# A change to a kernel

A Trainium2 kernel in Tile. Each change is traced through the code before it is run; then its result is given, and at the end why.

## The inputs

From the reference program:

~~~python
D_MODEL = 1024
BATCH = 1
SEQ = 1024
DEPTH = 1
DEC_BATCH = 8
DEC_SEQ = 8
PAST_LEN = 8192
PAGE_SIZE = 128
D_MIX = 2 * D_MODEL
D_M = D_MIX // 2
D_H = D_MIX - D_M
M_HEADS = 4
M_DV = D_M // M_HEADS
M_DK = M_DV // 2
CONV_W = 4
H_HEADS = 8
H_DK = D_H // H_HEADS
H_DV = D_H // H_HEADS
CHUNK = 64
EPS = 1e-6
SPLITS = (D_M, D_M, D_M, D_H, D_H, D_H, D_H)
N_IN = sum(SPLITS)
GATE_IN = 2 * M_HEADS * M_DK + D_M
kernel_name = "hybrid_mlstm_hgrn2_step"
_first_inputs = setup_inputs
_narrow_inputs = setup_inputs
~~~

The reference program's inputs, by name, type and shape:

~~~text
x_prompt: float32 [1, 1024, 1024]
x_sample: float32 [8, 8, 1024]
state_mlstm_conv: float32 [1, 8, 3, 1024]
state_mlstm_C: float32 [1, 8, 4, 128, 256]
state_mlstm_n: float32 [1, 8, 4, 128]
state_mlstm_m: float32 [1, 8, 4]
state_hgrn_S: float32 [1, 8, 8, 128, 128]
g_norm: float32 [1, 1024]
w_in: float32 [1, 1024, 7168]
conv_w: float32 [1, 4, 1024]
conv_b: float32 [1, 1024]
w_q: float32 [1, 4, 256, 128]
w_k: float32 [1, 4, 256, 128]
w_v: float32 [1, 4, 256, 256]
w_gate: float32 [1, 2048, 8]
b_gate: float32 [1, 8]
m_ln: float32 [1, 4, 256]
m_skip: float32 [1, 1024]
lb_param: float32 [2, 1024]
h_norm: float32 [1, 8, 128]
w_out: float32 [1, 2048, 1024]
g_final: float32 [1024]
~~~

## The kernel

This version passes the check below. Parts that the changes do not touch are left out, as marked.

~~~python
from contextlib import ExitStack
from itertools import islice
import numpy as np
import concourse.bass as bass
import concourse.tile as tile
from concourse import mybir
from concourse._compat import with_exitstack
F32 = mybir.dt.float32
F32R = mybir.dt.float32r
U8 = mybir.dt.uint8
AF = mybir.ActivationFunctionType
ALU = mybir.AluOpType
P = 128
DM = 1024
T = 1088
TP = 1024
NB = 8
CH = [(0, 384), (384, 384), (768, 320)]
U = 1152
VW = 258
HU = 576
# ... lines 22 to 25 left out
def hybrid_step(
    ctx: ExitStack,
    tc: tile.TileContext,
    x_prompt, x_sample, st_conv, st_C, st_n, st_m, st_S, g_norm, w_in, conv_w, conv_b,
    w_q, w_k, w_v, w_gate, b_gate, m_ln, m_skip, lb_param, h_norm, w_out, g_final,
    c_f32, c_mask,
    o_yp, o_ys, o_pconv, o_pC, o_pn, o_pm, o_pS, o_sconv, o_sC, o_sn, o_sm, o_sS,
):
    nc = tc.nc
    V, S, G, PE = nc.vector, nc.scalar, nc.gpsimd, nc.tensor
    ctx.enter_context(nc.allow_low_precision("exact float32 splits"))
    cp = ctx.enter_context(tc.tile_pool(name="cp", bufs=1))
    xp = ctx.enter_context(tc.tile_pool(name="xp", bufs=1))
    wp = ctx.enter_context(tc.tile_pool(name="wp", bufs=2))
    up = ctx.enter_context(tc.tile_pool(name="up", bufs=NUNIT))
    hp = ctx.enter_context(tc.tile_pool(name="hp", bufs=6))
    sp = ctx.enter_context(tc.tile_pool(name="sp", bufs=4))
    pm = ctx.enter_context(tc.tile_pool(name="pm", bufs=3, space=bass.MemoryType.PSUM))
    pl = ctx.enter_context(tc.tile_pool(name="pl", bufs=2, space=bass.MemoryType.PSUM))
    po = ctx.enter_context(tc.tile_pool(name="po", bufs=3, space=bass.MemoryType.PSUM))
    dp = ctx.enter_context(tc.tile_pool(name="dp", bufs=1, space=bass.MemoryType.DRAM))
    cnt = [0]
    def nm(s):
        cnt[0] += 1
        return f"{s}_{cnt[0]}"
    def unit(s="u", dt=F32):
        return up.tile([P, U], dt, tag="u", name=nm(s))
    def half(s="h", dt=F32):
        return hp.tile([P, HU], dt, tag="h", name=nm(s))
    def small(w, s="s", bufs=4):
        return sp.tile([P, w], F32, tag=f"{s}{w}", name=nm(s), bufs=bufs)
    def ps_mm():
        return pm.tile([P, 512], F32, tag="mm", name=nm("mm"))
    def ps_lv():
        return pl.tile([P, 512], F32, tag="lv", name=nm("lv"))
    def ps_o():
        return po.tile([P, 512], F32, tag="o", name=nm("o"))
    def f32(ap):
        return ap.bitcast(F32)
    def ordered(*ops):
        last = None
        for op in ops:
            if last is None:
                last = op()
            else:
                with tc.issue_after(getattr(last, "ins", last)):
                    last = op()
        return last
    def mm3(out, lhs, rhs, first, last):
        (lh, ll), (rh, rl) = lhs, rhs
        PE.matmul(out, lhsT=lh, rhs=rh, start=first, stop=False)
        PE.matmul(out, lhsT=lh, rhs=rl, start=False, stop=False)
        PE.matmul(out, lhsT=ll, rhs=rh, start=False, stop=last)
    def burst(mms, ready):
        for out, lhsT, rhs, start, stop in mms:
            i = PE.matmul(out, lhsT=lhsT, rhs=rhs, start=start, stop=stop)
            i = getattr(i, "ins", i)
            for r in ready:
                tc.add_manual_dep(i, getattr(r, "ins", r).name, mybir.DependencyInfo(
                    mybir.DependencyClass.NoSync, mybir.DependencyReason.DATA), reason="one run")
# ... lines 86 to 92 left out
    ident = fo["ident"]
# ... lines 94 to 110 left out
    def w_load(key, src):
        raw = wp.tile([P, 1024], F32, tag="wraw", bufs=3, name=nm("wraw"))
        wq[key] = raw
        return nc.sync.dma_start(out=raw.rearrange("p (k c) -> p k c", c=src.shape[-1]), in_=src)
    def w_split(key):
        raw = wq[key]
        hi = wp.tile([P, 1024], F32R, tag="whi", name=nm("whi"))
        lo = wp.tile([P, 1024], F32R, tag="wlo", name=nm("wlo"))
        wq[key] = (hi.rearrange("p (k c) -> p k c", c=P), lo.rearrange("p (k c) -> p k c", c=P))
        return S.copy(hi, raw), G.tensor_tensor(lo, raw, f32(hi), op=ALU.subtract)
    blocks = []
    for ft in range(8):
        blocks.append(("xm", ft))
    jobs = [("H", 0), ("M", 0), ("H", 1), ("M", 1), ("H", 2), ("M", 2), ("H", 3), ("M", 3),
            ("H", 4), ("H", 5), ("H", 6), ("H", 7)]
    for kind, h in jobs:
        if kind == "H":
            blocks += [("f", h), ("q", h), ("i", h), ("z", h)]
        else:
            blocks += [("om", 2 * h), ("om", 2 * h + 1), ("zm", 2 * h), ("zm", 2 * h + 1)]
    boff = {"xm": 0, "zm": 1024, "om": 2048, "f": 3072, "q": 4096, "i": 5120, "z": 6144}
    bidx = {b: i for i, b in enumerate(blocks)}
# ... lines 133 to 140 left out
    gB = unit("gB")
    xs = []
    def ntok(t):
        return P if t < 8 else 64
    def x_load(t):
        n = P if t < 8 else 64
        xt = unit("x")
        xs.append(xt)
        src = x_prompt[0, t * P:(t + 1) * P, :] if t < 8 else x_sample.rearrange("b t d -> (b t) d")
        return nc.sync.dma_start(out=xt[:n, :DM], in_=src)
    ordered(lambda: x_load(0), lambda: nc.sync.dma_start(out=CF, in_=c_f32),
            lambda: nc.sync.dma_start(out=gB[:, :DM], in_=g_norm.to_broadcast([P, DM])), lambda: x_load(1), lambda: x_load(2),
# ... lines 153 to 157 left out
    def rstd_of(ss, n, w, inv):
        G.tensor_scalar(ss[:n, :w], ss[:n, :w], scalar1=inv, scalar2=EPS, op0=ALU.mult, op1=ALU.add)
        return G.tensor_tensor(ss[:n, :w], ss[:n, :w], mhalf[:n, :w], op=ALU.pow)
    XH = xp.tile([P, 8 * T], F32R, name="XH")
    XL = xp.tile([P, 8 * T], F32R, name="XL")
# ... lines 163 to 166 left out
    def inorder(ins):
        i = getattr(ins, "ins", ins)
# ... lines 169 to 174 left out
    def x_norm(t):
        n = ntok(t)
        sq = xn[t] = unit("xsq")
        ss = small(1, "ss")
        inorder(S.activation(sq[:n, :DM], xs[t][:n, :DM], AF.Square, accum_out=ss[:n, :]))
        inorder(rstd_of(ss, n, 1, 1.0 / DM))
        inorder(V.scalar_tensor_tensor(sq[:n, :DM], xs[t][:n, :DM], ss[:n, :], gB[:n, :DM],
                                       op0=ALU.mult, op1=ALU.mult))
    def x_split(t):
        n = ntok(t)
        sq = xn.pop(t)
        c = min(t // 3, 2)
        o = t * P - CH[c][0]
        for kk in range(2):
            pt = ps_o() if kk else ps_lv()
            for k in range(4):
                kx = kk * 4 + k
                PE.transpose(pt[:, k * n:(k + 1) * n], sq[:n, kx * P:(kx + 1) * P], ident[:n, :n])
            pv = pt[:, :4 * n].rearrange("p (k c) -> p k c", c=n)
            hi = xchunk(XH, c)[:, kk * 4:kk * 4 + 4, o:o + n]
            lo = xchunk(XL, c)[:, kk * 4:kk * 4 + 4, o:o + n]
            inorder(S.copy(hi, pv))
            inorder(V.tensor_tensor(lo, pv, f32(hi), op=ALU.subtract))
# ... lines 198 to 201 left out
    for i in range(2):
        for ins in blk_split(i):
            inorder(ins)
# ... lines 205 to 213 left out
    def cost(n, cols):
        return n * (cols / 2.4 + 13.5) / 1000
    def in_block(*items):
        ws = []
        for kind, j, evac in items:
            i = bidx[(kind, j)]
            if i > 1 or len(items) == 1:
                if ("w", i) in wq and not isinstance(wq[("w", i)], tuple):
                    blk_split(i)
            ws.append(i)
        for i in ws:
            blk_load(i + 2)
        nxt = ws[-1] + 1
        if len(items) == 1:
            blk_split(nxt)
        for c, (t0, n) in enumerate(CH):
            xh, xl = xchunk(XH, c), xchunk(XL, c)
            for (kind, j, evac), i in zip(items, ws):
                wh, wl = wq[("w", i)]
                ps = ps_mm()
                for k in range(8):
                    mm3(ps[:, :n], (wh[:, k, :], wl[:, k, :]), (xh[:, k, :], xl[:, k, :]), k == 0, k == 7)
                    if k % 2 and k < 7:
                        yield cost(6, n)
                evac(c, t0, n, ps)
                yield cost(6, n)
    def twice(ap):
        return ap.rearrange("p (g d r) -> p g d r", g=2, r=32)
    def once(ap):
        return ap.rearrange("p (g r) -> p g r", g=2).unsqueeze(2).to_broadcast([P, 2, 2, 32])
# ... lines 244 to 252 left out
    pt = ps_o()
    PE.transpose(pt[:, :NPAR], PR[:NPAR, :], ident[:NPAR, :NPAR])
    V.tensor_copy(PAR, pt[:, :NPAR])
# ... lines 256 to 267 left out
    V.tensor_tensor(lbm, lbe[:, 0:8], lbe[:, 8:16], op=ALU.add)
    V.reciprocal(lbm, lbm)
    V.tensor_tensor(LB, lbe[:, 0:8], lbm, op=ALU.mult)
    V.tensor_scalar(OML, LB, scalar1=-1.0, scalar2=1.0, op0=ALU.mult, op1=ALU.add)
    NEW = cp.tile([P, 36], F32, name="NEW")
    NT_ = cp.tile([P, 32], F32, name="NT_")
    NTv = NT_.rearrange("p (b h) -> p h b", h=4)
    hist = unit("hist")
    nc.sync.dma_start(out=hist[:24, :DM], in_=st_conv[0].rearrange("b j d -> (b j) d"))
    nc.sync.dma_start(out=hist[:32, DM:U], in_=st_n[0].rearrange("b h k -> (b h) k"))
    FR = unit("front")
# ... lines 279 to 283 left out
    pt = ps_o()
    for ft in range(8):
        PE.transpose(pt[:, ft * 24:(ft + 1) * 24], hist[:24, ft * P:(ft + 1) * P], ident[:24, :24])
    PE.transpose(pt[:, 192:224], hist[:32, DM:U], ident[:32, :32])
    V.tensor_copy(FR[:, 0:192], pt[:, :192])
    V.tensor_copy(NT_, pt[:, 192:224])
# ... lines 290 to 295 left out
    def qkv_load(h):
        raw = wp.tile([P, 1024], F32, tag="wraw", bufs=3, name=nm("wqkv"))
        nc.sync.dma_start(out=raw[:, 0:256].rearrange("p (a c) -> p a c", c=P),
                          in_=w_q[0, h].rearrange("(a p) c -> p a c", p=P))
        nc.sync.dma_start(out=raw[:, 256:512].rearrange("p (a c) -> p a c", c=P),
                          in_=w_k[0, h].rearrange("(a p) c -> p a c", p=P))
        nc.sync.dma_start(out=raw[:, 512:1024].rearrange("p (a c) -> p a c", c=256),
                          in_=w_v[0, h].rearrange("(a p) c -> p a c", p=P))
        return raw
    def vcols(w):
        return w[:, 512:1040].rearrange("p (a c) -> p a c", c=264)
    def qkv_prep(h):
        wr = qkv_load(h)
        wh = unit("wqh", F32R)
        wl = unit("wql", F32R)
# ... lines 311 to 317 left out
        wT = half("wT")
        pt = ps_o()
        for b in range(2):
            for a in range(2):
                o, i = 512 + a * 256 + b * P, b * 2 + a
                PE.transpose(pt[:, i * P:(i + 1) * P], wr[:, o:o + P], ident)
        V.tensor_copy(wT[:, :512], pt)
        pg = ps_o()
        for b in range(2):
            PE.matmul(pg[:8, :256], lhsT=wgr[:, 8 + 2 * h + b, :], rhs=wT[:, b * 256:(b + 1) * 256],
                      start=b == 0, stop=b == 1)
        gv = sp.tile([P, 256], F32, tag="hn", name=nm("gv"), bufs=3)
        V.tensor_copy(gv[:8, :], pg[:8, :256])
        for a in range(2):
            PE.transpose(pg[:, 256 + a * 8:264 + a * 8], gv[:8, a * P:(a + 1) * P], ident[:8, :8])
# ... lines 333 to 336 left out
    def gate_part(h, qk, ready):
        pg = ps_o()
# ... lines 339 to 343 left out
        if h == 3:
            for j in range(4):
                t0 = 272 * j
                while t0 < 272 * j + 272:
                    t, r = t0 // P, t0 % P
                    w = min(P - r, 272 * j + 272 - t0)
                    if t < 8:
                        sel = ident[:, r:r + w]
                    else:
                        w, sel = 64, ident.rearrange("p (g d r) -> p g d r", g=2, d=2)[:, :, 0, :]
# ... lines 354 to 357 left out
        if h:
            V.tensor_tensor(GT, GT, pg[:, :272], op=ALU.add)
# ... lines 360 to 362 left out
    def front_conv(h, fts):
        cw, cb = par("conv_w"), par("conv_b")
        items, st = [], []
        for ft in fts:
            XB = unit("XB")
            G.memset(XB[:, 0:3], 0.0)
            sv = XB[:, 1027:1115].rearrange("p (b c) -> p b c", c=11)
            G.tensor_copy(sv[:, :, 0:3], HT[:, ft, :].rearrange("p (b j) -> p b j", j=3))
            mh = unit("xmh", F32R)
            ml = unit("xml", F32R)
# ... lines 373 to 381 left out
            items.append(("xm", ft, evac))
            st.append((ft, XB, sv, mh, ml))
        yield from in_block(*items)
        for ft, XB, sv, mh, ml in st:
            G.tensor_copy(CS[:, ft, 0:3], XB[:, 1024:1027])
            G.tensor_copy(CS[:, ft, 3:27].rearrange("p (b c) -> p b c", c=3), sv[:, :, 8:11])
            Y = unit("Y")
            V.tensor_scalar(Y[:, :1112], XB[:, 0:1112], scalar1=cw[:, ft:ft + 1], scalar2=cb[:, ft:ft + 1],
                            op0=ALU.mult, op1=ALU.add)
            for j in range(1, 4):
                V.scalar_tensor_tensor(Y[:, :1112], XB[:, j:j + 1112], cw[:, 8 * j + ft:8 * j + ft + 1], Y[:, :1112],
                                       op0=ALU.mult, op1=ALU.add)
            ch, cl = unit("xch", F32R), unit("xcl", F32R)
            xc = XB
            ys = Y[:, 1027:1115].rearrange("p (b c) -> p b c", c=11)[:, :, 0:8]
            xcs = xc[:, TP:T].rearrange("p (b c) -> p b c", c=8)
            S.activation(xc[:, :TP], Y[:, :TP], AF.Sigmoid)
            S.activation(xcs, ys, AF.Sigmoid)
            V.tensor_tensor(xc[:, :TP], Y[:, :TP], xc[:, :TP], op=ALU.mult)
            V.tensor_tensor(xcs, ys, xcs, op=ALU.mult)
            nc.sync.dma_start(out=xcd[ft], in_=xc[:, :T])
            S.copy(ch[:, :T], xc[:, :T])
            G.tensor_tensor(cl[:, :T], xc[:, :T], f32(ch[:, :T]), op=ALU.subtract)
            fr[ft] = dict(m=(mh, ml), c=(ch, cl))
    def front_v(h):
        wh, wl = qkv_w[h]
        xms = [fr[2 * h + a]["m"] for a in range(2)]
        for t in range(9):
            ps = ps_mm()
            u = t % 2
            if u == 0:
                vt = half("vt")
# ... lines 414 to 416 left out
            for a in range(2):
                o = 512 + a * 264
                mm3(ps[:, :264], (xms[a][0][:, t * P:(t + 1) * P], xms[a][1][:, t * P:(t + 1) * P]),
                    (wh[:, o:o + 264], wl[:, o:o + 264]), a == 0, a == 1)
            S.copy(vv[:, u, 0:256], ps[:, :256])
            if h:
                V.tensor_tensor(GTOK[:, t, :], GTOK[:, t, :], ps[:, 256:264], op=ALU.add)
# ... lines 424 to 427 left out
            elif u:
                nc.sync.dma_start(out=vd[h, :, (t - 1) * VW:(t + 1) * VW], in_=vt[:, :2 * VW])
    def front_qk(h):
# ... lines 431 to 433 left out
        for qk in range(2):
            qs = []
            parts.append(qs)
            for c in range(4):
                if c % 2 == 0:
                    qt = half("qk")
# ... lines 440 to 442 left out
                for a in range(2):
                    w = qk * 256 + a * P
                    mm3(ps[:, :272], (wh[:, w:w + P], wl[:, w:w + P]),
# ... lines 446 to 455 left out
    def gate_scan():
        ig, y, lf, t1, m, b = [unit(s)[0:4, :T] for s in ("ig", "gy", "glf", "gt", "gm", "gb")]
        nc.sync.dma_start(out=gd, in_=GT)
        gv = gd.rearrange("(j r) t -> r j t", r=32)
        for g, dst in ((0, ig), (1, y)):
            nc.sync.dma_start(out=dst.rearrange("p (j t) -> p j t", t=272), in_=gv[4 * g:4 * g + 4])
            V.tensor_scalar(dst, dst, scalar1=bgt[:, g:g + 1], scalar2=None, op0=ALU.add)
# ... lines 463 to 466 left out
        V.scalar_tensor_tensor(lf, y, 0.0, t1, op0=ALU.min, op1=ALU.subtract)
# ... lines 468 to 470 left out
        V.tensor_tensor(lm[0:4, :], lfs, m0t, op=ALU.add)
# ... lines 472 to 475 left out
        V.tensor_tensor_scan(m, t1, y, initial=0.0, op0=ALU.add, op1=ALU.max)
# ... lines 477 to 481 left out
        V.tensor_tensor(st, st, m[:, 0:TP].rearrange("p (b c) -> p b c", c=P)[:, 0:7, 127], op=ALU.add)
        V.tensor_copy(lfs, lm[0:4, :])
        V.tensor_tensor_scan(b, t1, lf, initial=0.0, op0=ALU.mult, op1=ALU.add)
        V.tensor_tensor(y, b, m, op=ALU.subtract)
        nc.sync.dma_start(out=rd, in_=y)
        V.tensor_tensor(ig, ig, b, op=ALU.subtract)
        nc.sync.dma_start(out=o_pm[0, 0].unsqueeze(1), in_=m[:, TP - 1:TP])
# ... lines 489 to 492 left out
        ps = ps_o()
        for t in range(8):
            PE.transpose(ps[:, t * 8:t * 8 + 4], ig[:, t * P:t * P + P], ident[0:4, 0:4])
            PE.transpose(ps[:, t * 8 + 4:t * 8 + 8], m[:, t * P:t * P + P], ident[0:4, 0:4])
        for j in range(4):
            for o, src in ((64, ig), (68, m)):
                PE.matmul(ps[32 * j:32 * j + 32, o:o + 4], lhsT=src[:, TP + win(j):TP + win(j) + 32],
                          rhs=ident[0:4, 0:4], start=True, stop=True)
# ... lines 501 to 503 left out
        co = unit("co")
        for kk in range(2):
            pt = ps_o()
            for k in range(4):
                PE.transpose(pt[:27, k * P:(k + 1) * P], CS[:, kk * 4 + k, :], ident)
            V.tensor_copy(co[:27, kk * 512:(kk + 1) * 512], pt[:27, :])
        nc.sync.dma_start(out=o_pconv[0, 0], in_=co[0:3, :DM])
        nc.sync.dma_start(out=o_sconv[0].rearrange("b j d -> (b j) d"), in_=co[3:27, :DM])
        yield 0.5
    ctxs = {}
# ... lines 514 to 520 left out
    def two_groups():
        KS = half("KS", F32R)
# ... lines 523 to 525 left out
    def mlstm_in(h):
        d = {}
        ctxs[("M", h)] = d
        d["om"], d["zm"] = [], []
        for a in range(2):
            om = unit("om")
            def evac(c, t0, n, ps, om=om):
                S.activation(om[:, t0:t0 + n], ps[:, :n], AF.Sigmoid)
            yield from in_block(("om", 2 * h + a, evac))
            d["om"].append(om)
        for a in range(2):
            zm = unit("zm")
# ... lines 538 to 540 left out
            yield from in_block(("zm", 2 * h + a, evac))
            d["zm"].append(zm)
    def layer_norm(ps, t, h):
# ... lines 544 to 549 left out
        V.tensor_scalar(dd, dd, scalar1=COLS[:, t, 4 + h:5 + h], scalar2=EPS, op0=ALU.max, op1=ALU.mult)
        G.tensor_tensor(dd, dd, mv[:, 1:2], op=ALU.add)
        G.tensor_tensor(dd, dd, mhalf[:, 0:1], op=ALU.pow)
        hn = sp.tile([P, 256], F32, tag="hn", name=nm("hn"), bufs=3)
        V.tensor_scalar(hn, ps[:, 0:256], scalar1=mv[:, 0:1], scalar2=dd, op0=ALU.subtract, op1=ALU.mult)
        return hn
    def mlstm_main(h):
        d = ctxs.pop(("M", h))
        mln, msk = par("m_ln"), par("m_skip")
        q, k, RB = unit("q"), unit("k"), unit("RB")
        vs = small(VW, "vs", bufs=2)
        nc.sync.dma_start(out=RB[:, :T], in_=rd[h:h + 1, :].to_broadcast([P, T]))
# ... lines 562 to 564 left out
        DT = unit("DT")
        for j in range(8):
            V.scalar_tensor_tensor(DT[:, j * P:(j + 1) * P], RB[:, j * P:(j + 1) * P], COLS[:, j, h:h + 1],
                                   fo["addm"], op0=ALU.add, op1=ALU.add)
        V.scalar_tensor_tensor(DT[:, TP:T], RB[:, TP:T], COLS[:, 8, h:h + 1], fo["addb"], op0=ALU.add, op1=ALU.add)
        S.activation(DT[:, :T], DT[:, :T], AF.Exp)
        S.activation(RB[:, :T], RB[:, :T], AF.Exp)
        Gt = RB
        yield 3.2
        CC = unit("CC", F32R)
        DTv = DT[:, :TP].rearrange("p (j t) -> p j t", t=P)
        def pair_prep(p):
            vr = half("vr")
            nc.sync.dma_start(out=vr[:, :2 * VW], in_=vd[h, :, p * 2 * VW:(p + 1) * 2 * VW])
            vhl = unit("vhl", F32R)
            S.copy(vhl[:, :2 * VW], vr[:, :2 * VW])
            G.tensor_tensor(vhl[:, HU:HU + 2 * VW], vr[:, :2 * VW], f32(vhl[:, :2 * VW]), op=ALU.subtract)
            c = slice(p * 256, (p + 1) * 256)
            qg, qv = half("qg"), half("qgl", F32R)
            V.tensor_tensor(qg[:, :256], q[:, c], Gt[:, c], op=ALU.mult)
# ... lines 585 to 587 left out
            for u in range(2):
                j = 2 * p + u
                PE.matmul(ps[:, u * P:(u + 1) * P], lhsT=k[:, j * P:(j + 1) * P], rhs=q[:, j * P:(j + 1) * P],
                          start=True, stop=True)
            for u in range(2):
                j = 2 * p + u
                PE.transpose(ps[:, 256 + u * P:256 + (u + 1) * P], k[:, j * P:(j + 1) * P], ident)
            sk, skl = half("sk"), unit("skl", F32R)
            V.tensor_tensor(sk[:, :256], ps[:, :256], DT[:, c], op=ALU.mult)
            V.tensor_tensor(sk[:, 256:512].rearrange("p (u c) -> p u c", c=P),
                            ps[:, 256:].rearrange("p (u c) -> p u c", c=P),
                            DTv[:, 2 * p:2 * p + 2, 127:128].to_broadcast([P, 2, P]), op=ALU.mult)
# ... lines 600 to 602 left out
            for u in range(2):
                a, b, v = u * P, 256 + u * P, u * VW
                out.append(((skl[:, a:a + P], skl[:, 512 + a:512 + a + P]), (skl[:, b:b + P], skl[:, 512 + b:512 + b + P]),
                            (qv[:, a:a + P], qv[:, 256 + a:256 + a + P]),
                            (vhl[:, v:v + VW], vhl[:, HU + v:HU + v + VW])))
            return out
        def turn_back(hn, tp, u2):
            for a in range(2):
                PE.transpose(tp[:, a * 256 + u2 * P:a * 256 + (u2 + 1) * P], hn[:, a * P:(a + 1) * P], ident)
        def onto_om(tp, pr):
            for a in range(2):
                oms = d["om"][a][:, pr * 256:(pr + 1) * 256]
                V.scalar_tensor_tensor(oms, tp[:, a * 256:(a + 1) * 256], mln[:, 2 * h + a:2 * h + a + 1], oms,
                                       op0=ALU.mult, op1=ALU.mult)
        tiles = pair_prep(0)
# ... lines 618 to 621 left out
        for j in range(8):
            Sv, kv, qv, vv = tiles[j]
            pu = ps_o()
            mm3(pu[:, :VW], kv, vv, True, True)
            pn = ps_o()
            mm3(pn[:, :VW], Sv, vv, True, j == 0)
            if j > 0:
                mm3(pn[:, :VW], qv, Cs, False, True)
            Cn = small(VW, "C", bufs=3)
            if j == 0:
                V.tensor_copy(Cn, pu[:, :VW])
            else:
                V.scalar_tensor_tensor(Cn, C, Gt[:, j * P + 127:j * P + 128], pu[:, :VW], op0=ALU.mult, op1=ALU.add)
            C = Cn
            if j < 7:
                o = (j % 2) * 2 * VW
                Cs = (CC[:, o:o + VW], CC[:, o + VW:o + 2 * VW])
                S.copy(Cs[0], C)
                V.tensor_tensor(Cs[1], C, f32(Cs[0]), op=ALU.subtract)
            if j > 0:
                if j % 2:
                    tp = ps_lv()
                turn_back(hn, tp, (j - 1) % 2)
                if j % 2 == 0:
                    onto_om(tp, j // 2 - 1)
            hn = layer_norm(pn, j, h)
# ... lines 648 to 654 stand in the diff
        G.tensor_copy(NEW[:, h:h + 1], C[:, 256:257])
        C0 = [unit("C0"), unit("C0")]
        C0v = [z[:, :1028].rearrange("p (b c) -> p b c", c=257) for z in C0]
        for i in range(2):
            nc.sync.dma_start(out=C0v[i][:, :, 0:256], in_=st_C[0, 4 * i:4 * i + 4, h].rearrange("b k v -> k b v"))
            G.tensor_copy(C0v[i][:, :, 256], NTv[:, h, 4 * i:4 * i + 4])
        kd = half("kd")
        G.tensor_copy(twice(kd[:, :P]), once(k[:, TP:T]))
        ps = ps_lv()
        PE.matmul(ps[:, 0:64], lhsT=kd[:, :P], rhs=q[:, TP:T], start=True, stop=True)
        PE.transpose(ps[:, 128:256], kd[:, :P], ident)
        Ss = half("Ss")
# ... lines 667 to 675 left out
        VH, VL = unit("VH", F32R), unit("VL", F32R)
# ... lines 677 to 680 left out
        qm = half("qm")
        G.memset(qm, 0.0)
        V.tensor_tensor(qm.rearrange("p (b c) -> p b c", c=72)[:, :, 0:8], q[:, TP:T].rearrange("p (b c) -> p b c", c=8),
                        Gt[:, TP:T].rearrange("p (b c) -> p b c", c=8), op=ALU.mult)
        yield 5.0
        pn = ps_o()
        for j in range(4):
            oj = pn[32 * j:32 * j + 32, :257]
            PE.matmul(oj, lhsT=Ss[:, win(j):win(j) + 32], rhs=vs[:, :257], start=True, stop=False)
        for e in range(2):
            for j in range(4):
                b = 2 * j + e
                oj = pn[32 * j:32 * j + 32, :257]
                PE.matmul(oj, lhsT=qm[:, b * 64 + win(j):b * 64 + win(j) + 32], rhs=C0v[b // 4][:, b % 4, :],
# ... lines 695 to 698 left out
        for a in range(2):
            PE.transpose(tp[:, a * P:(a + 1) * P], hn[:, a * P:(a + 1) * P], ident)
        for a in range(2):
            oms, ts = compact(d["om"][a][:, TP:T]), spread(tp[:, a * P:(a + 1) * P])
            for e in range(2):
                V.scalar_tensor_tensor(oms[:, e], ts[:, e], mln[:, 2 * h + a:2 * h + a + 1], oms[:, e],
                                       op0=ALU.mult, op1=ALU.mult)
        for a in range(4):
            for g in range(2):
                pu = ps_o()
                c = slice(a * VW, (a + 1) * VW)
                PE.matmul(pu[:, :VW], lhsT=KS[:, g * P:(g + 1) * P], rhs=VH[:, c], start=True, stop=False)
# ... lines 711 to 719 stand in the diff
            G.tensor_copy(NEWv[:, h, 4 * i:4 * i + 4], C0v[i][:, :, 256])
        for a in range(2):
# ... lines 722 to 739 stand in the diff
        nc.sync.dma_start(out=ra[:, :sum(MASKW)], in_=c_mask)
        o = 0
        for mk, w in zip(MK, MASKW):
            G.tensor_copy(mk, ra[:, o:o + w])
            o += w
    def hgrn_in(h):
        d = {}
        ctxs[("H", h)] = d
        f, k, q, iT, z = unit("f"), unit("hk"), unit("hq"), unit("iT"), unit("z")
        d.update(f=f, k=k, q=q, z=z, iT=iT)
        def ev_f(c, t0, n, ps):
            s = slice(t0, t0 + n)
            S.activation(f[:, s], ps[:, :n], AF.Sigmoid)
            S.activation(k[:, s], ps[:, :n], AF.Sigmoid, scale=-1.0)
            V.tensor_scalar(f[:, s], f[:, s], scalar1=OML[:, h:h + 1], scalar2=LB[:, h:h + 1],
                            op0=ALU.mult, op1=ALU.add)
            V.tensor_scalar(k[:, s], k[:, s], scalar1=OML[:, h:h + 1], scalar2=None, op0=ALU.mult)
        def ev_silu(dst):
            def ev(c, t0, n, ps):
                s = slice(t0, t0 + n)
                S.activation(dst[:, s], ps[:, :n], AF.Sigmoid)
                V.tensor_tensor(dst[:, s], dst[:, s], ps[:, :n], op=ALU.mult)
            return ev
        def ev_i(c, t0, n, ps):
            for u in range((n + 127) // 128):
                t = t0 // P + u
                if t == 8:
                    S.copy(twice(iT[:, TP:U]), once(ps[:, u * P:u * P + 64]))
                    continue
                dst = iT[:, t * P:(t + 1) * P]
                if t % 2:
                    dst = dst[:, ::-1]
                S.copy(dst, ps[:, u * P:(u + 1) * P])
        yield from in_block(("f", h, ev_f))
        yield from in_block(("q", h, ev_silu(q)))
        if h < 7:
# ... lines 776 to 782 stand in the diff
    def hgrn_main(h):
        d = ctxs.pop(("H", h))
        f, k, q, z, iT = d["f"], d["k"], d["q"], d["z"], d["iT"]
        hno = par("h_norm")[:, h:h + 1]
        A = unit("A")
        G.memset(A[:, :T], 0.0)
        A32 = sp.tile([P, 288], F32, tag="A32", name=nm("A32"), bufs=1)
        G.memset(A32, 0.0)
        Sf = unit("Sf")
        kp = k[:, :TP].rearrange("p (r two c) -> p r two c", two=2, c=P)
        sfp = Sf[:, :TP].rearrange("p (r two c) -> p r two c", two=2, c=P)
        def fold(Kn, n, second, ns):
# ... lines 795 to 828 left out
        Q1 = unit("Q1")
        G.tensor_copy(hv(Q1, T, 1)[:, :, 0, :], hv(q, T, 1)[:, :, 0, :])
        q1 = V.tensor_tensor(hv(Q1, T, 1)[:, :, 1, :], hv(q, T, 1)[:, :, 1, :], hv(f, T, 1)[:, :, 1, :], op=ALU.mult)
        K1 = unit("K1")
# ... lines 833 to 846 left out
        ps = ps_lv()
# ... lines 848 to 852 left out
        def products(n):
            W = T if n <= 4 else TP
            ng = W // (2 * n)
            QK = unit("QK")
# ... lines 857 to 860 left out
            V.tensor_tensor(hv(Sf, W, n)[:, :, 0, :], hv(Sf, W, n)[:, :, 0, :],
                            hv(f, W, n)[:, :, 1, n - 1:n].to_broadcast([P, ng, n]), op=ALU.mult)
            V.tensor_tensor(hv(f, W, n)[:, :, 1, :], hv(f, W, n)[:, :, 1, :],
                            hv(f, W, n)[:, :, 0, n - 1:n].to_broadcast([P, ng, n]), op=ALU.mult)
# ... lines 865 to 897 left out
                            G.tensor_copy(A[64 * g:64 * g + 32, TP + 32 * g:TP + 32 * g + 32],
                                          A32[64 * g:64 * g + 32, 256:288])
                else:
                    for b in range(P // n):
                        odd, g = b % 2, (P // n - 1 - b if b % 2 else b) // 2
                        c = P * odd + n * (2 * g + 1)
                        S.copy(A[n * b:n * b + n, 0:TP].rearrange("p (r c) -> p r c", r=4)[:, :, c:c + n],
                               ps[n * b:n * b + n, o:o + 4 * n].rearrange("p (r c) -> p r c", r=4))
        lower = []
        for n in (2, 4, 8):
            lower.append(products(n))
            yield 3.3
# ... lines 910 to 915 stand in the diff
            yield 3.0
        V.tensor_tensor(q[:, :T], q[:, :T], f[:, :T], op=ALU.mult)
        Vt = unit("V")
        for kk in range(3):
            pt = ps_o()
            for u in range(4 if kk < 2 else 1):
                t = kk * 4 + u
                PE.transpose(pt[:, u * P:(u + 1) * P], iT[:, t * P:(t + 1) * P], ident)
            w = 512 if kk < 2 else P
            S.copy(Vt[:, kk * 512:kk * 512 + w], pt[:, :w])
        KD = iT
        kdp = KD[:, :TP].rearrange("p (r two c) -> p r two c", two=2, c=P)
# ... lines 928 to 930 left out
        Vs, VH, VL = half("Vs", F32R), half("VH", F32R), half("VL", F32R)
# ... lines 932 to 937 left out
        qm = half("qm")
        G.memset(qm, 0.0)
        V.tensor_copy(qm.rearrange("p (b c) -> p b c", c=72)[:, :, 0:8], q[:, TP:T].rearrange("p (b c) -> p b c", c=8))
        S0 = unit("S0")
# ... lines 942 to 946 left out
        KDt = unit("KDt")
        KS = two_groups()
        for kk in range(3):
            pt = ps_lv() if kk < 2 else ps_o()
            for u in range(4 if kk < 2 else 1):
                t = kk * 4 + u
                PE.transpose(pt[:, u * P:(u + 1) * P], KD[:, t * P:(t + 1) * P], ident)
            if kk < 2:
                S.copy(KDt[:, kk * 512:(kk + 1) * 512], pt)
            else:
                for g in range(2):
                    r, c = slice(64 * g, 64 * g + 64), slice(g * P, (g + 1) * P)
                    S.copy(KS[r, c], pt[r, :P])
                    r = slice(64 * g + 32, 64 * g + 64)
                    V.tensor_tensor(KS[r, c], pt[r, :P], f32(KS[r, c]), op=ALU.subtract)
        yield 2.0
        def normed(ps, w):
            sq = half("osq")
# ... lines 965 to 968 left out
            V.tensor_tensor(sq[:, :w * P].rearrange("p (u c) -> p u c", c=P),
                            ps[:, :w * P].rearrange("p (u c) -> p u c", c=P),
                            ss[:, :w].unsqueeze(2).to_broadcast([P, w, P]), op=ALU.mult)
            return sq
        def turned(sq, w):
            tp = ps_lv()
            for u in range(w):
                PE.transpose(tp[:, u * P:(u + 1) * P], sq[:, u * P:(u + 1) * P], ident)
            return tp
        if h == 7:
            zh, zl = unit("zh", F32R), unit("zl", F32R)
            ctxs["last"] = (zh, zl)
        def last_split(o, n):
            if h == 7:
                S.copy(zh[:, o:o + n], z[:, o:o + n])
                lo = zl[:, o:o + n] if o < TP else zh[:, T:U]
                V.tensor_tensor(lo, z[:, o:o + n], f32(zh[:, o:o + n]), op=ALU.subtract)
        pks = []
        for hb in range(2):
            pk = ps_o()
            pks.append(pk)
            for u in range(4):
                j = hb * 4 + u
                PE.matmul(pk[:, u * P:(u + 1) * P], lhsT=KDt[:, j * P:(j + 1) * P], rhs=Vt[:, j * P:(j + 1) * P],
                          start=True, stop=True)
        states = []
        St = unit("St")
        for j in range(8):
# ... lines 997 to 1000 left out
            else:
                V.scalar_tensor_tensor(Sn, states[-1], f[:, j * P + 127:j * P + 128], pk, op0=ALU.mult, op1=ALU.add)
# ... lines 1003 to 1005 left out
        def outputs(hb):
            pq = ps_o()
            for u in range(4):
                j = hb * 4 + u
                PE.matmul(pq[:, u * P:(u + 1) * P], lhsT=A[:, j * P:(j + 1) * P], rhs=Vt[:, j * P:(j + 1) * P],
                          start=True, stop=j == 0)
                if j:
                    PE.matmul(pq[:, u * P:(u + 1) * P], lhsT=q[:, j * P:(j + 1) * P], rhs=states[j - 1],
# ... lines 1014 to 1024 left out
        pq = ps_o()
        for j in range(4):
            PE.matmul(pq[32 * j:32 * j + 32, :P], lhsT=A[:, TP + win(j):TP + win(j) + 32],
                      rhs=Vt[:, TP:U], start=True, stop=False)
        for e in range(2):
            for j in range(4):
                b = 2 * j + e
                PE.matmul(pq[32 * j:32 * j + 32, :P], lhsT=qm[:, b * 64 + win(j):b * 64 + win(j) + 32], rhs=S0v[:, b, :],
                          start=False, stop=e == 1)
        sq8 = normed(pq, 1)
        onto_z(sq0, 0)
        yield 2.6
        for g in range(2):
            pk = ps_o()
            PE.matmul(pk, lhsT=KS[:, g * P:(g + 1) * P], rhs=VH[:, :512], start=True, stop=False)
            PE.matmul(pk, lhsT=KS[:, g * P:(g + 1) * P], rhs=VL[:, :512], start=False, stop=True)
            for a in range(4):
                b = 4 * g + a
                V.scalar_tensor_tensor(S0v[:, b, :], S0v[:, b, :], f[:, TP + 8 * b + 7:TP + 8 * b + 8],
# ... lines 1044 to 1049 stand in the diff
            V.scalar_tensor_tensor(zz[:, a], ts[:, a], hno, zz[:, a], op0=ALU.mult, op1=ALU.mult)
# ... lines 1051 to 1062 stand in the diff
            hi, lo = unit("woh", F32R)[:, :1024], unit("wol", F32R)[:, :1024]
        S.copy(hi, raw)
# ... lines 1065 to 1085 stand in the diff
    def mm_out(ps, t, mx, w, first, last):
        if t < 8:
            mm3(ps, mx, w, first, last)
        else:
            for full in ((True, False) if first else (False, True)):
                if full:
                    PE.matmul(ps, lhsT=mx, rhs=w[0], start=first, stop=last)
                else:
                    PE.matmul(ps, lhsT=mx, rhs=w[1], start=False, stop=False)
    def out_part(hf, t, g):
        n = ntok(t)
# ... lines 1097 to 1116 stand in the diff
        jk = ps_lv()
        S.activation(jk[:n, :], xr[:n, :512], AF.Square, accum_out=SS[:n, t, hf:hf + 1])
        if hf == 0:
            nc.sync.dma_start(out=y0d[t * P:t * P + n, :], in_=xr[:n, :512])
            return
        gf = ctxs["gf"]
        y0 = half("y0")
        nc.sync.dma_start(out=y0[:n, :512], in_=y0d[t * P:t * P + n, :])
        V.tensor_tensor(y0[:n, :512], y0[:n, :512], gf[:n, 0:512], op=ALU.mult)
        y1 = half("y1")
        V.tensor_tensor(y1[:n, :512], xr[:n, :512], gf[:n, 512:1024], op=ALU.mult)
        rs = small(1, "rs")
        V.tensor_tensor(rs[:n, :], SS[:n, t, 0:1], SS[:n, t, 1:2], op=ALU.add)
        V.tensor_scalar(rs[:n, :], rs[:n, :], scalar1=1.0 / DM, scalar2=EPS, op0=ALU.mult, op1=ALU.add)
        G.tensor_tensor(rs[:n, :], rs[:n, :], mhalf[:n, 0:1], op=ALU.pow)
        dst = o_yp[0, t * P:(t + 1) * P, :] if t < 8 else o_ys.rearrange("b t d -> (b t) d")
        S.activation(y0[:n, :512], y0[:n, :512], AF.Copy, scale=rs[:n, :])
        V.tensor_scalar(y1[:n, :512], y1[:n, :512], scalar1=rs[:n, :], scalar2=None, op0=ALU.mult)
        nc.sync.dma_start(out=dst[:, 512:1024], in_=y1[:n, :512])
        nc.sync.dma_start(out=dst[:, 0:512], in_=y0[:n, :512])
    def run(gen):
        for _ in gen:
            pass
    def chain(*gens):
# ... lines 1141 to 1147 stand in the diff
            a += w * ratio
            while a > 0.0:
                c = next(side, None)
                if c is None:
                    break
                a -= c
        run(side)
# ... lines 1155 to 1170 stand in the diff
    for h in range(4):
        front_v(h)
        if h < 3:
            qkv_prep(h + 1)
        if h < 3:
            run(front_conv(h + 1, (2 * h + 2,)))
        else:
            masks()
            run(islice(side, 12))
        front_qk(h)
        if h < 3:
            run(front_conv(h + 1, (2 * h + 3,)))
    run(islice(side, 12))
    gates = gate_scan()
    run(islice(gates, 1))
    us = 4 * sum(cost(24, n) for _, n in CH)
    with tc.manual_schedule(engines={mybir.EngineType.PE}):
        for i, (kind, h) in enumerate(jobs[:-1]):
            main = (hgrn_main if kind == "H" else mlstm_main)(h)
            extra = 0.0
# ... lines 1191 to 1211 stand in the diff
    i = np.arange(128)
    f = {}
    f["ident"] = np.eye(128)
    f["addm"] = np.where(i[:, None] <= i[None, :], 0.0, -1e30)
    j = np.arange(64)
    sj = 32 * (i // 64) + i % 32
    a = np.where((sj[:, None] // 8 == j[None, :] // 8) & (sj[:, None] <= j[None, :]), 0.0, -1e30)
    f["addb"] = a
    f["vmask"] = (i[:, None] % 32) // 8 == np.arange(4)[None, :]
    f["first"] = (i[:, None] % 64) < 32
    cf = np.concatenate([np.asarray(f[k], np.float32) for k, _ in F32_PARTS], 1)
    ms = []
# ... lines 1224 to 1258 left out
_INS = ["x_prompt", "x_sample", "state_mlstm_conv", "state_mlstm_C", "state_mlstm_n", "state_mlstm_m",
        "state_hgrn_S", "g_norm", "w_in", "conv_w", "conv_b", "w_q", "w_k", "w_v", "w_gate", "b_gate", "m_ln",
        "m_skip", "lb_param", "h_norm", "w_out", "g_final"]
_OUTS = [(1, 1024, 1024), (8, 8, 1024), (1, 1, 3, 1024), (1, 1, 4, 128, 256), (1, 1, 4, 128), (1, 1, 4),
         (1, 1, 8, 128, 128), (1, 8, 3, 1024), (1, 8, 4, 128, 256), (1, 8, 4, 128), (1, 8, 4), (1, 8, 8, 128, 128)]
def kernel(**inputs):
    import concourse.bacc as _bacc
    from concourse.bass_utils import run_bass_kernel_spmd as _run
# ... lines 1267 to 1273 left out
    for i, shape in enumerate(_OUTS):
# ... lines 1275 to 1279 left out
~~~

## The check

Each version is built for the chip and then run in the instruction-level simulator with its race detector on. The run must end, and the outputs must be finite and agree with the reference within bounds. A version can fail by a data race, a semaphore race, a deadlock, NaN or inf, wrong values, a read of memory that it has not written, or a refusal by the build. The simulator fills memory that was never written with NaN and refuses most reads of bytes that still belong to an earlier tile. Tile gives a tile its slot at its first write; tiles of one tag take their slots in the order in which the code first writes them, while other ready work may be reordered; a deadlock over slots is found when the kernel is built.

## Change 1, to the kernel above

~~~diff
--- before.py
+++ after.py
@@ -648,7 +648,7 @@
             if j % 2 and j < 5:
                 tiles += pair_prep(j // 2 + 2)
                 yield 2.4
-            yield 2.8
+            yield 2.8 if j else 4.2
         turn_back(hn, tp, 1)
         onto_om(tp, 3)
         nc.sync.dma_start(out=o_pC[0, 0, h], in_=C[:, 0:256])
@@ -711,9 +711,9 @@
                 PE.matmul(pu[:, :VW], lhsT=KS[:, g * P:(g + 1) * P], rhs=VL[:, c], start=False, stop=True)
                 b = 4 * g + a
                 cv = C0v[g][:, a, :]
-                V.scalar_tensor_tensor(cv, cv, Gt[:, TP + 8 * b + 7:TP + 8 * b + 8], pu[:, :257],
-                                       op0=ALU.mult, op1=ALU.add)
-            yield 1.0
+                new = V.scalar_tensor_tensor(cv, cv, Gt[:, TP + 8 * b + 7:TP + 8 * b + 8], pu[:, :257],
+                                             op0=ALU.mult, op1=ALU.add)
+            yield 1.3
         NEWv = NEW[:, 4:36].rearrange("p (b h) -> p h b", h=4)
         for i in range(2):
             nc.sync.dma_start(out=o_sC[0, 4 * i:4 * i + 4, h].rearrange("b k v -> k b v"), in_=C0v[i][:, :, 0:256])
@@ -722,18 +722,19 @@
             ft = 2 * h + a
             xc = unit("xcr")
             nc.sync.dma_start(out=xc[:, :T], in_=xcd[ft])
-            V.scalar_tensor_tensor(xc[:, :T], xc[:, :T], msk[:, ft:ft + 1], d["om"][a][:, :T],
-                                   op0=ALU.mult, op1=ALU.add)
+            with tc.issue_after(getattr(new, "ins", new)):
+                V.scalar_tensor_tensor(xc[:, :T], xc[:, :T], msk[:, ft:ft + 1], d["om"][a][:, :T],
+                                       op0=ALU.mult, op1=ALU.add)
             G.tensor_tensor(xc[:, :T], xc[:, :T], d["zm"][a][:, :T], op=ALU.mult)
             nc.sync.dma_start(out=mixd[ft], in_=xc[:, :T])
             yield 1.8
-        if h == 3:
-            pt = ps_o()
-            PE.transpose(pt[:36, :P], NEW, ident)
-            nt = half("nt")
-            V.tensor_copy(nt[:36, :P], pt[:36, :P])
-            nc.sync.dma_start(out=o_pn[0, 0], in_=nt[0:4, :P])
-            nc.sync.dma_start(out=o_sn[0].rearrange("b h k -> (b h) k"), in_=nt[4:36, :P])
+    def norm_states():
+        pt = ps_o()
+        PE.transpose(pt[:36, :P], NEW, ident)
+        nt = half("nt")
+        V.tensor_copy(nt[:36, :P], pt[:36, :P])
+        nc.sync.dma_start(out=o_pn[0, 0], in_=nt[0:4, :P])
+        nc.sync.dma_start(out=o_sn[0].rearrange("b h k -> (b h) k"), in_=nt[4:36, :P])
     MK = [cp.tile([P, w], U8, name=f"mk{i}") for i, w in enumerate(MASKW)]
     def masks():
         ra = unit("mra")
@@ -776,7 +777,17 @@
             yield from in_block(("i", h, ev_i))
             yield from in_block(("z", h, ev_silu(z)))
         else:
-            yield from in_block(("i", h, ev_i), ("z", h, ev_silu(z)))
+            for i in range(3):
+                wo_load(0, i)
+            for n, c in enumerate(in_block(("i", h, ev_i), ("z", h, ev_silu(z))), 1):
+                if n == 8:
+                    for i in range(3):
+                        wo_split(0, i)
+                    wo_load(0, 3)
+                    ctxs["mix0"] = mix_prep(0, 0, True)
+                elif n == 16:
+                    wo_split(0, 3)
+                yield c
     def pairs(ap, off, step, n, istep, m):
         a = ap[:, off:off + 1]
         return bass.AP(a.tensor, a.offset, [a.ap[0], [step, 2], [istep, m]])
@@ -910,6 +921,8 @@
         upper = [products(16)]
         yield 2.0
         level_run(lower)
+        if h == 4:
+            norm_states()
         yield 2.0
         for n in (32, 64):
             upper.append(products(n))
@@ -1044,6 +1057,7 @@
                                        pk[:, a * P:(a + 1) * P], op0=ALU.mult, op1=ALU.add)
         nc.sync.dma_start(out=o_sS[0, :, h].rearrange("b k v -> k b v"), in_=S0v)
         onto_z(sq1, 1)
+        yield 2.4
         tp = turned(sq8, 1)
         zz, ts = compact(z[:, TP:T]), spread(tp[:, :P])
         for a in range(2):
@@ -1051,12 +1065,16 @@
         last_split(TP, 64)
         if h < 7:
             nc.sync.dma_start(out=mixd[8 + h], in_=z[:, :T])
-        yield 3.0
+        yield 0.6
     wo = {}
-    def wo_prep(hf, i):
+    wo_raw = {}
+    def wo_load(hf, i):
         raw = wp.tile([P, 1024], F32, tag="wraw", bufs=3, name=nm("woraw"))
         nc.sync.dma_start(out=raw.rearrange("p (k c) -> p k c", c=512),
                           in_=w_out[0, i * 256:(i + 1) * 256, hf * 512:(hf + 1) * 512].rearrange("(k p) c -> p k c", p=P))
+        wo_raw[(hf, i)] = raw
+    def wo_split(hf, i):
+        raw = wo_raw.pop((hf, i))
         if hf == 0 or i >= 6:
             hi, lo = XH[:, i * 1024:(i + 1) * 1024], XL[:, i * 1024:(i + 1) * 1024]
         else:
@@ -1065,21 +1083,24 @@
         (G if hf == 0 and i % 2 else V).tensor_tensor(lo, raw, f32(hi), op=ALU.subtract)
         for a in range(2):
             wo[(hf, 2 * i + a)] = (hi[:, a * 512:(a + 1) * 512], lo[:, a * 512:(a + 1) * 512])
+    def wo_prep(hf, i):
+        wo_load(hf, i)
+        wo_split(hf, i)
     SS = cp.tile([P, 9, 2], F32, name="SS")
     acc = {}
-    def mix_prep(t, g):
+    def mix_prep(t, g, early=False):
         n, w = ntok(t), (8 if g == 0 else 7)
-        raw = wp.tile([P, 1024], F32, tag="wraw", bufs=3, name=nm("mraw"))
+        raw = unit("mraw")[:, :1024] if early else wp.tile([P, 1024], F32, tag="wraw", bufs=3, name=nm("mraw"))
         nc.sync.dma_start(out=raw[:, :w * n].rearrange("p (k c) -> p k c", c=n),
                           in_=mixd[8 * g:8 * g + w, :, t * P:t * P + n].rearrange("k p c -> p k c"))
-        hi = wp.tile([P, 1024], F32R, tag="whi", name=nm("mhi"))
+        hi = unit("mhi", F32R)[:, :1024] if early else wp.tile([P, 1024], F32R, tag="whi", name=nm("mhi"))
         if t == 8:
             rv = raw[:, :w * n].rearrange("p (k c) -> p k c", c=n)
             hv = hi[:, :w * P].rearrange("p (k c) -> p k c", c=P)
             S.copy(hv[:, :, :n], rv)
             V.tensor_tensor(hv[:, :, n:], rv, f32(hv[:, :, :n]), op=ALU.subtract)
             return [hv[:, k, :] for k in range(w)]
-        lo = wp.tile([P, 1024], F32R, tag="wlo", name=nm("mlo"))
+        lo = unit("mlo", F32R)[:, :1024] if early else wp.tile([P, 1024], F32R, tag="wlo", name=nm("mlo"))
         S.copy(hi[:, :w * n], raw[:, :w * n])
         V.tensor_tensor(lo[:, :w * n], raw[:, :w * n], f32(hi[:, :w * n]), op=ALU.subtract)
         return [(hi[:, k * n:(k + 1) * n], lo[:, k * n:(k + 1) * n]) for k in range(w)]
@@ -1097,20 +1118,33 @@
         if g == 0:
             acc[(hf, t)] = ps_mm()
         ps = acc[(hf, t)]
-        mx = mix_prep(t, g)
+        mx = ctxs.pop("mix0") if (hf, t, g) == (0, 0, 0) else mix_prep(t, g)
         for k in range(len(mx)):
-            mm_out(ps, t, mx[k], wo[(hf, g * 8 + k)], g == 0 and k == 0, False)
+            stop = (hf, t, g, k) in ((0, 0, 1, 6), (0, 1, 1, 6))
+            mm_out(ps, t, mx[k], wo[(hf, g * 8 + k)], g == 0 and k == 0, stop)
             if k % 2 or k + 1 == len(mx):
                 yield cost(6, 512)
+    def x_res(xr, hf, t):
+        src = x_prompt[0, t * P:(t + 1) * P, :] if t < 8 else x_sample.rearrange("b t d -> (b t) d")
+        nc.sync.dma_start(out=xr[:ntok(t), :512], in_=src[:, hf * 512:(hf + 1) * 512])
+    part = {}
+    def out_store(t):
+        if t == 0:
+            part[1] = unit("xr")
+        part[t] = part[1][:, t * HU:(t + 1) * HU]
+        x_res(part[t], 0, t)
+        V.tensor_tensor(part[t][:, :512], part[t][:, :512], acc.pop((0, t)), op=ALU.add)
     def out_done(hf, t):
         n = ntok(t)
-        ps = acc.pop((hf, t))
         zh, zl = ctxs["last"]
         mx = (zh[:, t * P:(t + 1) * P], zl[:, t * P:(t + 1) * P]) if t < 8 else zh[:, TP:U]
-        mm_out(ps, t, mx, wo[(hf, 15)], False, True)
-        src = x_prompt[0, t * P:(t + 1) * P, :] if t < 8 else x_sample.rearrange("b t d -> (b t) d")
-        xr = half("xr")
-        nc.sync.dma_start(out=xr[:n, :512], in_=src[:, hf * 512:(hf + 1) * 512])
+        if hf == 0 and t in part:
+            ps, xr = ps_o(), part[t]
+            mm3(ps, mx, wo[(hf, 15)], True, True)
+        else:
+            ps, xr = acc.pop((hf, t)), half("xr")
+            mm_out(ps, t, mx, wo[(hf, 15)], False, True)
+            x_res(xr, hf, t)
         V.tensor_tensor(xr[:n, :512], xr[:n, :512], ps[:n, :], op=ALU.add)
         if t == 8:
             V.tensor_tensor(xr[:n, :512], xr[:n, :512], ps[n:2 * n, :], op=ALU.add)
@@ -1141,7 +1175,7 @@
         for g in gens:
             yield from g
     STEPS = 48
-    HEAD = {"H": 47.0, "M": 47.6}
+    HEAD = {"H": 47.2, "M": 53.4}
     def weave(side, main, ratio):
         a = 0.0
         for w in main:
@@ -1155,16 +1189,19 @@
     def with_gates(main, gates):
         for i, w in enumerate(main):
             yield w
-            if i in (1, 4, 8, 11):
+            if i in (1, 4, 11, 13):
                 yield from islice(gates, 1)
         yield from gates
+    EARLY = 5
     def early_out():
-        for j in range(8):
-            wo_prep(0, j)
-            yield 0.0
-        for g in range(2):
-            for t in range(3):
+        for t in range(EARLY):
+            for g in range(2):
+                if t == 0:
+                    for i in range(4 + 2 * g, 6 + 2 * g):
+                        wo_prep(0, i)
                 yield from out_part(0, t, g)
+            if t < EARLY - 3:
+                out_store(t)
     side = chain(*[(hgrn_in if kind == "H" else mlstm_in)(h) for kind, h in jobs], early_out())
     qkv_prep(0)
     run(front_conv(0, (0, 1)))
@@ -1191,21 +1228,21 @@
             if i == 0:
                 main, extra = with_gates(main, gates), 9.0
             weave(islice(side, STEPS), main, us / (HEAD[kind] + extra))
-    weave(side, hgrn_main(7), 56.0 / HEAD["H"])
-    for t in range(9):
-        out_done(0, t)
-        if t + 3 < 9:
-            run(chain(out_part(0, t + 3, 0), out_part(0, t + 3, 1)))
-        if t < 6:
-            wo_prep(1, t)
-    wo_prep(1, 6)
-    wo_prep(1, 7)
-    gf = unit("gf")
-    ctxs["gf"] = gf
-    nc.sync.dma_start(out=gf[:, :DM], in_=g_final.unsqueeze(0).to_broadcast([P, DM]))
-    for t in (8, *range(8)):
-        run(chain(out_part(1, t, 0), out_part(1, t, 1)))
-        out_done(1, t)
+        weave(side, hgrn_main(7), (us / 2 + EARLY * cost(45, 512)) / HEAD["H"])
+        for t in range(9):
+            out_done(0, t)
+            if t + EARLY < 9:
+                run(chain(out_part(0, t + EARLY, 0), out_part(0, t + EARLY, 1)))
+            if t < 6:
+                wo_prep(1, t)
+        wo_prep(1, 6)
+        wo_prep(1, 7)
+        gf = unit("gf")
+        ctxs["gf"] = gf
+        nc.sync.dma_start(out=gf[:, :DM], in_=g_final.unsqueeze(0).to_broadcast([P, DM]))
+        for t in (8, *range(8)):
+            run(chain(out_part(1, t, 0), out_part(1, t, 1)))
+            out_done(1, t)
 F32_PARTS = [("ident", 128), ("addm", 128), ("addb", 64), ("vmask", 4), ("first", 1)]
 MASKW = [288, 144, 144, 144, 128, 128]
 def _constants():
~~~

### Trace

1. Hunks in order.
   - `mlstm_main`: yield weights change, and `new` names the last state update on V.
   - `issue_after(new)` wraps one V op per `a`.
   - `norm_states` leaves `mlstm_main` and is called in `hgrn_main` at h == 4 (one `o` bank, one half).
   - `hgrn_in(7)` loads `wraw` tiles, writes XH/XL and calls `mix_prep(0, 0, True)` on units.
   - `hgrn_main`: yields only.
   - `wo_prep` is split into `wo_load` and `wo_split`.
   - `mix_prep` gains `early` (tag `u` in place of `wraw`/`whi`/`wlo`).
   - `out_part` pops `mix0` and closes two groups early. `out_store` and `part` park two results in one unit. `out_done` takes `ps_o` for those.
   - HEAD and the gate positions change.
   - EARLY = 5 sets `early_out` and the tail loop. The tail moves inside `manual_schedule` for PE.

2. `new` and the yields. `new` is the op with g = 1, a = 3 and sits on V ahead of the wrapped op on V, so the edge points backwards and no cycle arises. Do slower ratios let a main read inputs not yet produced? `us` is 4·(4.164 + 4.164 + 3.524) = 47.4. For M the ratio is 47.4/53.4 = 0.89. The two `zm` blocks cost 23.7, so they need about 26.7 of main time. The 4.2 and 2.8 yields of the j loop alone give 4.2 + 7·2.8 = 23.8, with at least 3.2, 2.4 four times and 5.0 more before `d["zm"]` is used. That is enough. `om` was produced by the previous weave. For H1 to H6 the ratio goes from 1.009 to 1.004. The yields between lines 795 and 900 are partly left out, but the shift is half a percent.

3. `norm_states`. NEW columns come from `mlstm_main(0..3)`. Job order puts M3 before H4, so all 36 columns are written earlier in the code, and Tile tracks the read. Its operands are the old ones.

4. Early weights over XH. Does `wo_split(0, 0..2)` overwrite activations still to be read? Each item yields at k = 1, 3, 5 and after `evac`: 4 yields, 8 per chunk for two items. n == 8 therefore comes after chunk 0 for both blocks. Chunk 0 should hold 8·384 = 3072 columns (the body of `xchunk` is left out), and i = 0..2 write 0..3071. n == 16 comes after chunk 1, and i = 3 writes 3072..4095, inside chunk 1. `early_out` writes i = 4..7 after the whole block. The writes follow the reads in code, and Tile orders them.

5. `wraw` has 3 slots. Before the joint block, raw i is split and raw z is still unsplit. Three `wo_load` calls follow: z, wo0, wo1 fill the slots and wo2 waits for z. The z split is issued on S and G when `in_block` starts. It needs `whi`/`wlo` slots freed by the q block's matmuls, which are earlier on PE. Neither queue waits for the wo2 DMA, so this drains.

6. `mix0` reads `mixd[0:8]`, columns 0..127, written by all four `mlstm_main`. The side is 24 steps into job 0 before the loop, and 11·48 more end after H7's q block. So i and z of H7, and `mix0`, run beside `hgrn_main(7)`, after M3. `mixd[14]` comes from `hgrn_main(6)`, also complete in code. w = 8, n = 128 fills 1024 columns of a 1152 unit.

7. Weight names. t = 0, g = 0 reads keys 0..7, made by i = 0..3. g = 1 reads 8..14, made by i = 4..7 before use. Key 15 exists for `out_done`. Stops at k = 6 match 7 entries in g = 1.

8. `part`. `out_store(0)` sets part[1] to the unit and part[0] to columns 0..575. `out_store(1)` slices part[1] at 576..1151 while it still names the whole unit. The halves are disjoint, and 512 columns fit. The V add reads one PSUM and one SBUF operand. `ps_o` with `mm3(..., True, True)` starts its own group, so the sum is complete.

9. Tag `mm`: `pm` has bufs=3, and one `[P, 512]` F32 tile is one bank. Trips of `early_out`:
   - t = 0 takes mm A, and `out_store(0)` pops it.
   - t = 1 takes mm B, and `out_store(1)` pops it.
   - `t < EARLY - 3` means t < 2, so t = 2, 3, 4 take three tiles and keep them: acc(0,2), acc(0,3), acc(0,4). All three slots are held.

10. The tail loop, t = 0. `out_done(0, 0)` finds 0 in `part`, uses `ps_o()`, and pops nothing from acc. No `mm` slot comes free. Then `if t + EARLY < 9` holds (5 < 9), and `out_part(0, 5, 0)` runs `acc[(hf, t)] = ps_mm()` with a first matmul into a fourth live `mm` tile. Its slot must come from acc(0,2).

11. When is acc(0,2) released? Its last accessors are `mm_out(ps, t, mx, wo[(hf, 15)], False, True)` on PE and the V add in `out_done(0, 2)`. Both come in the t = 2 trip, after `out_part(0, 5)` at t = 0 and `out_part(0, 6)` at t = 1.

12. Could the scheduler hoist that matmul? Outside manual scheduling, ready work may pass a blocked instruction. But the diff indents this loop into `with tc.manual_schedule(engines={mybir.EngineType.PE})`, so PE keeps the code's order. The first matmul of `out_part(0, 5, 0)` waits for a slot that only a later PE matmul plus its V read can free. The cycle is closed. The old loop with 3 tiles popped acc(0,t) before it took acc(0,t+3), so three slots sufficed; there `out_done(0, 0)` freed one.

13. Could acc(0,3) or acc(0,4) free instead? Their closing matmuls come at t = 3 and t = 4, later still. Stopping the groups of t = 0 and 1 early does not help, since those tiles are already gone.

14. Remaining places. In the tail, `wo_prep(1, t)` takes two units per trip for six trips beside `zh`, `zl` and later `gf`. The `part` unit is read last at t = 1. NUNIT is left out, so no sum is formed. The new gate positions still end with `yield from gates`, so `rd` and COLS are complete in code before M0.

15. Weighing. Steps 2 to 8 close. Steps 9 to 12 give four live tiles on three `mm` slots with PE held in code order, which is certain on every schedule and met while slots are assigned. The forecast is a deadlock over slots, reported by the build. The residual doubt is how strictly `manual_schedule` holds PE order.

Verdict before the run: it deadlocks (chance of passing: 8 in 100).

### Result

The version deadlocked.

~~~text
DeadlockException: Deadlock detected!
Tile xr_1589_12003 (needed by I-12006, InstDMACopy from kernel.py::1129) is waiting for a slot of tag 'h' of pool 'hp' (bufs=6); all of that tag's slots are held by xr_1553_11826, xr_1565_11899, xr_1575_11955, xr_1580_11970, xr_1585_11985, xr_1587_11994.
Tile mm_1531_11690 (needed by I-11697, InstMatmult from kernel.py::76) is waiting for a slot of tag 'mm' of pool 'pm' (bufs=3); all of that tag's slots are held by mm_1483_11314, mm_1501_11478, mm_1518_11595.
Tile mhi_1545_11765 (needed by I-11767, InstTensorCopy from kernel.py::1104) is waiting for a slot of tag 'whi' of pool 'wp' (bufs=2); all of that tag's slots are held by mhi_1533_11693, mhi_1536_11723.
Tile mraw_1559_11866 (needed by I-11867, InstDMACopy from kernel.py::1094) is waiting for a slot of tag 'wraw' of pool 'wp' (bufs=3); all of that tag's slots are held by mraw_1544_11763, mraw_1547_11793, mraw_1556_11836.
If the tiles on a line above must be live at the same time, raise bufs= for their tag or give some of them another tag.
  line 1313, in kernel: with tile.TileContext(nc, schedule_with_timeline_sim=True) as tc:
~~~

## Trying a fix

Steps 10 to 12 found this fault. The message's mm_1531_11690 is the tile of `out_part(0, 5, 0)`; its holders mm_1483_11314, mm_1501_11478 and mm_1518_11595 are t = 2, 3, 4. The `h`, `whi` and `wraw` lines follow. Each new tile must start after an `acc.pop` instead.

~~~diff
--- before.py
+++ after.py
@@ -1232,6 +1232,6 @@
         for t in range(9):
             out_done(0, t)
-            if t + EARLY < 9:
-                run(chain(out_part(0, t + EARLY, 0), out_part(0, t + EARLY, 1)))
+            if EARLY <= t + 3 < 9:
+                run(chain(out_part(0, t + 3, 0), out_part(0, t + 3, 1)))
             if t < 6:
                 wo_prep(1, t)
~~~

Trips t = 2 to 5 now start tiles 5 to 8, each after `out_done` closed and popped one, so at most three `mm` tiles live and none is skipped. EARLY and the parked pair stay. `wo_prep(1, 0)` and `wo_prep(1, 1)` move ahead of tile 5; their units were needed anyway. The left-out NUNIT, or a fault hidden behind the deadlock, is the remaining risk, judged small. Chance of passing: 87 in 100.

The patched version passed the check.

The run confirms that starting tiles 5 to 8 in trips 2 to 5 removes the deadlock and that the outputs stay within bounds; the patched version was not run on a chip. The patch cures the fault, and the demand for units under the left-out NUNIT, named as a risk, was accepted. It gives up starting output tiles in trips 0 and 1, while EARLY = 5 and the parked pair stay.

## Why change 1 failed

The deciding rule comes from the kernel's `bufs=3` and from the message: with all slots of a tag held, a new tile needs a release that does not itself wait, through an engine's order or a dependency, for that tile's first write. Before the change, `out_done(0, t)` popped `acc` in every trip, t = 0 included, ahead of the request for tile t + 3. That pairing protected these lines.

On a chip. The build stops while the instructions are being ordered, so no program exists and nothing reaches a chip.

The trace in hindsight. Steps 9 to 12 decided it, and they hold.

Step 12 rests on an assumed strictness of `manual_schedule`; the deadlock agrees with it without proving it. Step 4 leans on the left-out body of `xchunk`, and step 2 on left-out yields. The patched version keeps the early weight writes, `mix0`, `part` and the moved `norm_states`, so the check accepts them together, along with the unit demand that step 14 left unsummed because NUNIT is left out. No run tested any of these hunks alone.

To carry over. When a change lets some loop trips skip the release of a pooled tile, recount the live tiles before each new request on a queue kept in code order. Check that the release comes first in that order; the distance between request and release must follow the open tiles (three here), not the number of tiles started early (five).
